# A change to a kernel

A Trainium2 kernel in raw Bass. Each change is traced through the code before it is run; then its result is given, and at the end why.

## The inputs

From the reference program:

~~~python
D_MODEL = 1024
BATCH = 1
SEQ = 512
DEPTH = 2
DN_HEADS = 4
DN_DK = 128
DN_DV = 128
DN_CONV = 4
DN_CHUNK = 64
DN_WIDTH = DN_HEADS * DN_DV
POOL_WINDOWS = (2, 4, 8, 16)
POOL_GROUP = 128
POOL_WIDTH = POOL_GROUP * len(POOL_WINDOWS)
SA_HEADS = 4
SA_HEAD_DIM = 128
SA_WIDTH = SA_HEADS * SA_HEAD_DIM
IDX_HEADS = 4
IDX_DIM = 64
TOPK_MAX = 256
Q_BLOCK = 128
ROPE_THETA = 10000.0
NORM_EPS = 1e-6
N_BRANCH = 3
BRANCH_WIDTH = 512
SPLIT_SIZES = (DN_WIDTH, DN_WIDTH, DN_WIDTH, DN_WIDTH, DN_HEADS, DN_HEADS,
               POOL_WIDTH, POOL_WIDTH,
               SA_WIDTH, SA_WIDTH, SA_WIDTH, SA_WIDTH, IDX_HEADS * IDX_DIM, IDX_DIM, IDX_HEADS,
               N_BRANCH * D_MODEL)
IN_WIDTH = sum(SPLIT_SIZES)
DEPTH_2 = 1
N_HEADS = 8
N_KV = 2
HEAD_DIM = 64
HPG = N_HEADS // N_KV
NSA_WIDTH = N_HEADS * HEAD_DIM
KV_WIDTH = N_KV * HEAD_DIM
ROPE_DIM = HEAD_DIM // 4
ROPE_THETA_2 = 500000.0
CMP_BLOCK = 32
CMP_STRIDE = 16
SLC_BLOCK = 64
N_SLC = 16
WINDOW = 512
def setup_inputs(seed=0):
    out = dict(first_inputs(seed))
    for name, value in second_inputs(seed + 1).items():
        if name != "x":
            out[name + "_2"] = value
    return out
def setup_inputs(seed=0):
    import zlib
    import numpy as np
    out = dict(_drawn_inputs(seed))
    spreads = {}
    factors = {'gate_b': 8.0,
     'dn_onorm': 5.524,
     'q_norm': 8.0,
     'k_norm': 8.0,
     'norm1_w_2': 8.0,
     'q_norm_w_2': 8.0,
     'k_norm_w_2': 21.816,
     'phi_k_pos_2': 64.0,
     'phi_v_pos_2': 194.68,
     'conv_b_2': 11.097,
     'lru_ba_2': 64.0,
     'lru_bx_2': 47.536,
     'norm2_w_2': 19.763}
    for name, (base, spread) in spreads.items():
        noise = np.random.default_rng([zlib.crc32(name.encode()), seed]).standard_normal(out[name].shape)
        drawn = base * np.exp(spread * noise) if base else spread * noise
        out[name] = jnp.asarray(drawn.astype(out[name].dtype))
    for name, factor in factors.items():
        out[name] = (out[name] * factor).astype(out[name].dtype)
    return out
~~~

## The kernel

This version passes the check below. Parts that the changes do not touch are left out, as marked.

~~~python
import math
from contextlib import ExitStack
import numpy as np
import concourse.bass as bass
from concourse import mybir
F32 = mybir.dt.float32
F32R = mybir.dt.float32r
ACT = mybir.ActivationFunctionType
ALU = mybir.AluOpType
AXX = mybir.AxisListType.X
T = 512
D = 1024
# ... lines 13 to 76 left out
def pack_units(I):
# ... lines 78 to 84 left out
    for n, key in enumerate(keys):
# ... lines 86 to 122 left out
        elif kind == "f2":
            _, q, d, a = key
# ... lines 125 to 130 left out
        self.at, self.parts, self.n = {}, [], 0
# ... lines 132 to 134 left out
        self.at[name] = (self.n, self.n + a.shape[1])
# ... lines 136 to 143 left out
def constants():
# ... lines 145 to 148 left out
    c.add("mean", np.full((128, 128), 1.0 / 128.0))
# ... lines 150 to 191 left out
def column_names():
    at, n = {}, 0
# ... lines 194 to 198 left out
    sizes += [("nrmA", 8), ("nrmB", 8), ("qn2", 1), ("kn2", 3), ("qswap2", 1), ("kswap2", 3), ("conv2", 32), ("convb", 8), ("ba", 8),
              ("bx", 8), ("lam", 8), ("posk", 16), ("posv", 16)]
    for name, k in sizes:
        at[name] = (n, n + k)
        n += k
    return at, n
def pack_columns(I):
    at, n = column_names()
# ... lines 207 to 230 left out
    put("conv2", I["conv_w_2"][0].reshape(4, 8, 128).transpose(2, 1, 0).reshape(128, 32))
# ... lines 232 to 236 left out
    put("posv", I["phi_v_pos_2"][0].reshape(16, 128).T)
    return c
class Nothing:
    def then_inc(self, sem, n=1):
# ... lines 241 to 260 stand in the diff
    "dve_sums": "acc acc2 f_sq f_t",
}
SEM_OF = {step: name for name, steps in SHARED.items() for step in steps.split()}
class Counts:
    def __init__(self, nc, stack):
        self.nc, self.stack, self.counting = nc, stack, True
# ... lines 267 to 279 left out
    def sig(self, name, *key, by=1):
        s = self.sem(name)
        if not name.startswith("free"):
            of = SEM_OF.get(name, name)
            self.n[of] = self.n.get(of, 0) + by
            if self.counting:
                assert (name, key) not in self.value, (name, key)
                self.value[(name, key)] = self.n[of]
        if self.counting:
            assert (name, key) not in self.used, (name, key)
            self.used.add((name, key))
        assert (name, key) in self.value, (name, key)
        return s, by
    def dma(self, name, *key):
        return self.sig(name, *key, by=16)
    def at(self, name, *key):
        return (None, 0) if self.counting else (self.sem(name), self.value[(name, key)])
# ... lines 297 to 304 left out
    def wait_ge(self, sem, value):
        if self.e is not None and self.passed.get(sem.name, 0) < value:
            self.passed[sem.name] = value
            self.e.wait_ge(sem, value)
    def dma(self, out, in_):
        return NOTHING if self.e is None else self.e.dma_start(out, in_)
class Vec(Lane):
    def tt(self, out, a, b, op):
        return NOTHING if self.e is None else self.e.tensor_tensor(out, a, b, op)
# ... lines 314 to 321 left out
    def cp(self, out, a):
        return NOTHING if self.e is None else self.e.tensor_copy(out, a)
# ... lines 324 to 331 left out
    def addred(self, out, a, b, scale, init, red, acc):
        return NOTHING if self.e is None else self.e.tensor_tensor_reduce(out, a, b, scale, init, ALU.add, red, acc)
# ... lines 334 to 337 left out
class Act(Lane):
    both = False
    def act(self, out, a, func, scale=1.0, bias=None, acc=None):
        if self.e is None:
            return NOTHING
        if func == ACT.Ln and not self.both:
            self.e.preload_act_table_set("natural_log_exp_and_others")
        if func in (ACT.Ln, ACT.Tanh):
            self.both = func == ACT.Ln
        kw = {}
        if bias is not None:
            kw["bias"] = bias
        if acc is not None:
            kw["accum_out"] = acc
        return self.e.activation(out, a, func, scale=scale, **kw)
    def cp(self, out, a):
        return NOTHING if self.e is None else self.e.activation(out, a, ACT.Copy)
# ... lines 355 to 359 left out
    def mm(self, out, lhsT, rhs, start, stop, share=False):
        return NOTHING if self.e is None else self.e.matmul(out, lhsT, rhs, start=start, stop=stop, skip_group_check=share)
# ... lines 362 to 367 left out
    for _ in main:
# ... lines 369 to 400 left out
    for _ in range(n):
# ... lines 402 to 409 left out
def build(nc, units, consts, tabA, tabB, cols, poolw, lruw, phi1, phi2, x_in, x_out, cpack, apack, bpack):
# ... lines 411 to 417 left out
    names, _ = column_names()
    ctx = ExitStack()
    bk = Counts(nc, ctx)
    sig, dma, at, nth = bk.sig, bk.dma, bk.at, bk.nth
# ... lines 422 to 486 left out
    def sb(name, shape, dt=F32, stack=ctx):
        return stack.enter_context(nc.sbuf_tensor(name, shape, dt))
    banks = [ctx.enter_context(nc.psum_tensor(f"bank{i}", [128, 512], F32)) for i in range(8)]
# ... lines 490 to 496 left out
    tmp = [sb(f"tmp{i}", [128, T]) for i in range(4)]
# ... lines 498 to 501 left out
    nacc, nr = sb("nacc", [128, T]), sb("nr", [128, T])
# ... lines 503 to 506 left out
    pad = [pads[:, i, :] for i in range(2)]
# ... lines 508 to 510 left out
    qk_d = nc.dram_tensor("qk", [128, 8, T], F32).ap()
# ... lines 512 to 517 left out
    layer = []
    for l in range(2):
        L = Tiles()
        layer.append(L)
        xstack.close()
        lay, dn, dtmp, p3, p4 = ExitStack(), ExitStack(), ExitStack(), ExitStack(), ExitStack()
        L.yA = sb(f"yA{l}", [128, 4, T], stack=lay)
        L.bias3 = sb(f"bias{l}", [128, 256 + 384 + 512], stack=lay)
        L.wi = sb(f"wi{l}", [128, 4, 4], stack=lay)
        L.qi, L.ki = sb(f"qi{l}", [128, 2, T], stack=dn), sb(f"ki{l}", [128, T], stack=dn)
        L.rw = sb(f"rw{l}", [128, T], stack=dn)
        L.tpc = sb(f"tpc{l}", [128, 2, 4, 4], stack=dn)
        L.gcol = sb(f"gcol{l}", [128, 2, 4, 4], stack=dn)
        L.egl = sb(f"egl{l}", [128, 4, 4], stack=dn)
        L.qf, L.kf, L.vf = [sb(f"{n}f{l}", [128, 4, T], stack=dn) for n in "qkv"]
        L.hb2 = sb(f"hb{l}", [128, 24], stack=dn)
        L.aT = sb(f"aT{l}", [128, 4, 4, 128], stack=dtmp)
        L.lT = sb(f"lT{l}", [128, 4, 4, 128], stack=dtmp)
        L.kd = L.lT
        L.ik, L.iks = [L.lT[:, c, :, :].rearrange("p a b -> p (a b)") for c in range(2)]
        L.X0 = sb(f"X0{l}", [128, 4, 4, 128], stack=dtmp)
        L.vn, L.Sx = L.X0[:, 0, :, :], [L.X0[:, 1 + i, :, :] for i in range(2)]
        L.XT0 = sb(f"XT0{l}", [128, 4, 4, 128], stack=dtmp)
        L.Y = [sb(f"Y{e}{l}", [128, T], stack=dtmp) for e in range(2)]
        L.ER = sb(f"ER{l}", [128, 4, T], stack=dtmp)
        L.E, L.R = [L.ER[:, e, :] for e in range(2)], [L.ER[:, 2 + e, :] for e in range(2)]
        kv = sb(f"kv{l}", [128, 4, T], stack=dtmp)
        L.kb, L.vb = [kv[:, e, :] for e in range(2)], [kv[:, 2 + e, :] for e in range(2)]
        L.M, L.inv = kv[:, 0:2, :].rearrange("p a (j i) -> p (a j) i", i=32), kv[:, 2:4, :]
        L.X, L.XT = L.inv[:, 0, :].rearrange("p (i c) -> p i c", c=16), L.inv[:, 1, :].rearrange("p (c i) -> p c i", i=32)
        L.aa4 = L.E + L.R
        L.aa4k = [L.aT[:, c, :, :].rearrange("p a b -> p (a b)") for c in range(4)]
        L.m8s = sb(f"m8s{l}", [128, 8], stack=dtmp)
        L.scs = sb(f"scs{l}", [128, T], stack=dtmp)
# ... lines 552 to 557 stand in the diff
        sb(f"dr_index{l}", [128, 3, T], stack=dr)
        L.rwr = sb(f"rwr{l}", [128, T], F32R, stack=dr)
# ... lines 560 to 565 stand in the diff
        lr.close()
        L.Lx = [sb(f"Lx{l}{i}", [128, T], stack=p3) for i in range(3)]
        L.qs, L.ks = [sb(f"{n}{l}", [128, 4, T], stack=p3) for n in ("qs", "ks")]
        sb(f"gapa{l}", [128, 80], stack=p3)
        L.acc = sb(f"acc{l}", [128, 8, T], stack=p3)
        L.cdg = sb(f"cdg{l}", [128, 128], stack=p3)
        L.pw = sb(f"pw{l}", [128, 4, 128], stack=p3)
        L.m8 = sb(f"m8{l}", [128, 16], stack=p3)
        L.st2 = sb(f"stat{l}", [128, 8], stack=p3)
        L.gt = [sb(f"gt{l}0", [128, T], stack=p3)]
        sb(f"gapy{l}", [128, 104], stack=p3)
        L.yh, L.yl = [sb(f"{n}{l}", [128, 4, T], F32R, stack=p3) for n in ("yh", "yl")]
        L.vs, L.zc = [sb(f"{n}{l}", [128, 4, T], stack=p3) for n in ("vs", "zc")]
        L.Px = sb(f"Px{l}", [128, 5 * 384], stack=p3)
# ... lines 580 to 582 left out
        L.mh, L.ml = [sb(f"{n}{l}", [128, 8, T], F32R, stack=p4) for n in ("mh", "ml")]
# ... lines 584 to 639 left out
    xcs, rr, ii, aa, gy = [lt[0], nacc], lt[1], lt[2], lt[3], nr
    kept_tiles = [kept4[:, i, :] for i in range(4)] + [nacc, nr, tmp[0], tmp[1]]
# ... lines 642 to 653 left out
    ident, ones, mean, blk, eps = C("ident"), C("ones"), C("mean"), C("blk"), C("eps")
# ... lines 655 to 672 left out
    def quad_done(b, *key):
        return done(*key, 3) if b == 3 else at("quad", *key, b)
    def pass_done(k, *key):
        return done(*key, k // 2) if k % 2 else at("pass", *key, k)
# ... lines 677 to 683 stand in the diff
        return 3 - j if j < 4 else 2 + j % 2
    def gelu_bank(c):
        return 1 + 6 * (c % 2)
    tile_of = {what: i for i, what in enumerate(rows_and_gates())}
    def gate_bank(j):
        return tile_of["gate", j] % 2 if j >= 4 else j
    def row_bank(c):
        return tile_of["row", c] % 2
# ... lines 692 to 697 left out
    def tensor_program(e):
# ... lines 699 to 706 left out
        def bank(b, *key):
            if held[b]:
                pe.wait_ge(*at(f"free{b}", *held[b]))
            held[b] = key
            bk.turn(f"free{b}", *key)
            return banks[b][:]
# ... lines 713 to 777 left out
        def norm(w, frees):
            def total():
                pe.wait_ge(*at("consts"))
                pe.wait_ge(*at("nacc", w, 7))
                pe.mm(bank(7, "norm", w), ones, nacc[:], True, True).then_inc(*sig("norm_mm", w))
# ... lines 783 to 787 left out
        def front1(l):
            for _ in tile(("small", l), 4, ("small", l), f"n{l}"):
                pass
            for c in range(12):
                for _ in tile(("p", l, 128 * c), 4 + (c + 1) % 4, ("conv", l, c), f"n{l}"):
                    pass
        def proj(l):
# ... lines 795 to 802 stand in the diff
                for kind, i in rows_and_gates():
                    if kind == "row":
                        yield tile(("p", l, 3080 + 128 * i), row_bank(i), ("qk", l, i), g), row(i)
                    else:
                        yield tile(gate_key(l, i), gate_bank(i), ("gate", l, i), g), idle(1)
            yield from lagged(jobs())
        def sums(b, x, name, *key):
            o = bank(b, name, *key)
            for c, q in enumerate(Q4):
                t = pe.mm(o[q, :], ones[:, 0:32], x[c][:], True, True)
            t.then_inc(*sig(f"{name}_mm", *key))
        def spread(mix, name, *key):
            pe.wait_ge(*at("spreadr"))
            pe.wait_ge(*at(f"{name}_mix", *key))
            for c, q in enumerate(Q4):
                t = pe.mm(bank(4 + c, f"{name}_row", *key, c), spreadr[q, 0:1].broadcast_to([32, 128]), mix[q, :], True, True)
            t.then_inc(*sig(f"{name}_up", *key))
# ... lines 820 to 827 left out
        def delta(l):
            L, aa4 = layer[l], layer[l].aa4
            yield
            pe.wait_ge(*at("dn_sq", l, 0, 3))
            sums(4, aa4, "dn", l, 0)
            pe.wait_ge(*at("dn_sq", l, 1, 3))
            sums(5, L.aa4k, "dn", l, 1)
            yield
            yield
            spread(L.mix[0], "dn", l, 0)
            yield
            spread(L.mix[1], "dn", l, 1)
            yield
            yield
            o = bank(4, "tp", l)
# ... lines 843 to 846 left out
            t.then_inc(*sig("tp", l))
            yield
            o = bank(5, "gl", l)
            pe.wait_ge(*at("free4", "tp", l))
            pe.mm(o[:, 0:16], ident[:, 127:128].broadcast_to([128, 128]), L.tpc[:, 0, :, :], True, True).then_inc(*sig("gl", l))
            yield
            for n in range(5):
                if n in (0, 2):
                    pe.wait_ge(*at("pick"))
                    pe.wait_ge(*at("g_mix", l))
                    for m in (n, n + 1):
                        pe.mm(bank(4 + m % 2, "G", l, m), spreadr[R1, 1 + m:2 + m].broadcast_to([8, 128]), L.gx[R1, :], True, True).then_inc(*sig("h_g", l, m))
                if n > 0:
# ... lines 860 to 864 left out
                    blocks(o7, kT, lambda i: kT[:, sq4(i)]).then_inc(*sig("h_kk", l, h))
                yield
            yield from idle(INVERSE)
            def head(h, e):
# ... lines 869 to 873 left out
                blocks(o, flat(L.lT), lambda i: L.X0[:, h, i, :]).then_inc(*sig("h_w", l, h))
# ... lines 875 to 880 left out
                t.then_inc(*sig("h_kv", l, h))
                yield
                for n in range(3):
# ... lines 884 to 890 left out
                    t.then_inc(*sig("h_r", l, h, n))
# ... lines 892 to 894 left out
                pe.wait_ge(*at("free7", "vt", l, h))
# ... lines 896 to 898 left out
                t.then_inc(*sig("h_uw", l, h))
# ... lines 900 to 902 left out
            for n in range(4):
                if n > 0:
                    o = bank(4, "vn", l, n)
                    pe.wait_ge(*at("free6", "w", l, 3))
                    pe.wait_ge(*at("free7", "S", l, n - 1))
                    for h in range(4):
                        t = pe.mm(o[:, sq4(h)], L.kf[:, h, sq4(n)], L.Sx[(n - 1) % 2][:, h, :], True, True)
                    t.then_inc(*sig("sc_w", l, n))
                yield
                pe.wait_ge(*(at("free4", "vn", l, n) if n > 0 else at("vn0", l)))
                if n < 3:
# ... lines 914 to 916 left out
                    t.then_inc(*sig("sc_s", l, n))
# ... lines 918 to 923 left out
                t.then_inc(*sig("sc_o", l, n))
                yield
        def select(l):
            L = layer[l]
            for b in range(1, 4):
                nk = 128 * (b + 1)
                yield from idle(SELECT[b - 1])
                for p in range(2):
                    pe.wait_ge(*at("ki", l))
                    pe.wait_ge(*at("qi", l, p))
                    for e in range(2):
                        r = slice(64 * e, 64 * e + 64)
                        t = pe.mm(bank(2 + e, "sel", l, b, 2 * p + e)[:, 0:nk], L.qi[r, p, sq4(b)], L.ki[r, 0:nk], True, True)
# ... lines 937 to 940 left out
        def front3(l):
            L, g = layer[l], f"n{l}"
            for j in range(4):
# ... lines 944 to 956 left out
                if j == 0:
                    pe.wait_ge(*at("on_sq", l, 3))
                    sums(4, L.aa4, "on", l)
                if j == 2:
                    spread_parts(L.mix, "on", l)
# ... lines 962 to 967 stand in the diff
                o = bank(2, "pm", l, i)
                pe.wait_ge(*at("free1", "pl", l, i))
                pe.wait_ge(*at("p3_in", l, "ks"))
                pe.mm(o, L.pw[:, i, :], tmp[(3 * i + 2) % 4][:], True, True).then_inc(*sig("pl_mm", l, i))
# ... lines 972 to 980 left out
        def merge(l, n):
            L = layer[l]
# ... lines 983 to 994 left out
        def sparse(l):
            L, u = layer[l], blocks4
            yield from idle(8)
            for n in range(len(u) + 4):
# ... lines 999 to 1010 left out
                    for i in range(b + 1):
                        t = pe.tr(o[:, sq4(i)], L.Lxr[(n - 2) % 3][:, sq4(i)], identr[:])
                    t.then_inc(*sig("sp_t", l, n - 2))
                if n < len(u):
# ... lines 1015 to 1021 stand in the diff
            g = f"m{w}"
            quad((key[0] + "q",) + key[1:], [("x", w, b) for b in range(4)], lambda k: at("hl", g, k), xh, xl)
            for m in range(4, 8):
                n = take(*key, m)
# ... lines 1026 to 1029 left out
        def proj2():
            def query(c):
                yield
                pe.wait_ge(*at("q2_sq", c))
                pe.mm(bank(4, "q2_mm", c), blk, tmp[c % 2][:], True, True).then_inc(*sig("q2_mm", c))
            def key(j):
                yield
                pe.wait_ge(*at("k2_sq", j))
                pe.mm(bank(5, "k2_mm", j), blk, tmp[2 + j][:], True, True).then_inc(*sig("k2_mm", j))
# ... lines 1039 to 1097 left out
        def lru():
            def gates(c):
# ... lines 1100 to 1103 left out
                pe.mm(o3, lw[c % 2][:, 1, :], xcs[c % 2][:], True, True).then_inc(*sig("lru_mm", c))
# ... lines 1105 to 1147 left out
        def nsa():
            yield from idle(2)
            pe.wait_ge(*at("kcr"))
            pe.wait_ge(*at("q2r", 3))
# ... lines 1152 to 1195 left out
            for n in range(len(u) + 3):
# ... lines 1197 to 1202 left out
                if n < len(u):
                    b, j, c, w = u[n]
                    nk = 128 * (b + 1)
                    pe.wait_ge(*at("k2r", 1))
# ... lines 1207 to 1259 left out
        for _ in proj2():
# ... lines 1261 to 1267 left out
    def scalar_program(e):
        ac = Act(e)
# ... lines 1270 to 1286 left out
        def rnorm(out, src, b, ln_key, name, *key, scale=1.0):
            ac.act(out, src, ACT.Ln, scale, eps).then_inc(*sig(f"free{b}", *ln_key))
            ac.wait_ge(*at(f"free{b}", *ln_key))
            ac.act(out, out, ACT.Exp, -0.5).then_inc(*sig(name, *key))
        def raw_high(w, k):
            ac.act(raw[w][0][:, k, :], xts[w][:, k, :], ACT.Identity, K(norm_of[w], k), 0.0).then_inc(*sig("xh", w, k))
        def square(w, k):
            x = xts[w][:, k, :]
            if k == 0:
                ac.act(norm_sum(w)[:], x, ACT.Square, D ** -0.5).then_inc(*sig("sq", w, 0))
            else:
                if k > 4:
                    ac.wait_ge(*at("nacc", w, k - 4))
                ac.act(tmp[k % 4][:], x, ACT.Square, D ** -0.5).then_inc(*sig("sq", w, k))
        def norm(w):
            key, g = quads[w], feeds[w]
            rooted, split_k = False, 0
            for j in range(5):
# ... lines 1305 to 1308 left out
                if not rooted and 2 * j >= turn_of[w]:
                    ac.wait_ge(*at("norm_mm", w))
                    ac.act(nr[:], banks[7][:], ACT.Ln, 1.0, eps).then_inc(*sig("free7", "norm", w))
                    ac.wait_ge(*at("free7", "norm", w))
                    ac.act(banks[7][:], nr[:], ACT.Exp, -0.5).then_inc(*sig("nrb", w))
                    ac.act(nr[:], nr[:], ACT.Exp, -0.5).then_inc(*sig("nr", w))
# ... lines 1315 to 1324 left out
        def gate(l, j):
            n, m, g, b = (1, 0, 2)[j // 8], j % 8, gate_at(j), gate_bank(j)
            bias = layer[l].hb2[:, 8 * n + m:8 * n + m + 1]
# ... lines 1328 to 1332 left out
        def front1(l):
            L = layer[l]
# ... lines 1335 to 1338 left out
            for c in range(12):
# ... lines 1340 to 1345 left out
                else:
                    ac.wait_ge(*at("conv_v", l, c - 2, 4))
                ac.act(cv[:], banks[b][:], ACT.Identity, K(f"conv{l}", 4 * c + 3), 0.0).then_inc(*sig("conv_0", l, c))
# ... lines 1349 to 1355 left out
                ac.act(th[:], cv[:], ACT.Tanh, 0.5).then_inc(*sig("conv_th", l, c))
                if c >= 4:
                    f, h = c // 4 - 1, c % 4
                    ac.wait_ge(*at("conv_v", l, c - 4, 4))
                    ac.act((L.aa4, L.aa4k)[f][h][:], (L.qf, L.kf)[f][:, h, :], ACT.Square, 0.5).then_inc(*sig("dn_sq", l, f, h))
        def proj(l):
            def index_q(c):
                x = row_tiles(c)[0]
                if c == 0:
                    ac.wait_ge(*at("conv_v", l, 11, 4))
                ac.wait_ge(*done("p", l, 5128 + 128 * c))
# ... lines 1367 to 1373 stand in the diff
                else:
# ... lines 1375 to 1384 stand in the diff
                ac.wait_ge(*(at("conv_v", l, 11, 4) if j < 6 else at(f"spill{gate_at(j)}", "gate", l, j - 2)))
                gate(l, j)
                yield
            def jobs():
# ... lines 1389 to 1396 left out
        def delta(l):
            L, aa4 = layer[l], layer[l].aa4
            ac.wait_ge(*at("hb2", l))
            yield
            for f in range(2):
                ac.wait_ge(*at("dn_mm", l, f))
                rnorm(aa4[f][:], banks[4 + f][:], 4 + f, ("dn", l, f), "dn_r", l, f)
# ... lines 1404 to 1414 left out
            ac.wait_ge(*at("gl", l))
            ac.act(L.egl[:].rearrange("p b c -> p (b c)"), banks[5][:, 0:16], ACT.Exp).then_inc(*sig("egl", l))
            ac.wait_ge(*at("free5", "gl", l))
# ... lines 1418 to 1420 left out
            for n in range(5):
                if n < 4:
                    e = n % 2
                    ac.wait_ge(*at("h_g", l, n))
# ... lines 1425 to 1444 left out
            def head(h, e):
                s = 4 + e
                ac.wait_ge(*at("h_w", l, h))
# ... lines 1448 to 1451 left out
                ac.wait_ge(*at("h_kv", l, h))
                ac.act(L.vb[e], banks[7][:], ACT.Copy, 0.5).then_inc(*sig("free7", "vt", l, h))
# ... lines 1454 to 1457 left out
                ac.wait_ge(*at("h_uw", l, h))
# ... lines 1459 to 1463 left out
            for n in range(4):
                yield
                ac.wait_ge(*at("sc_o", l, n))
                ac.cp(L.yA[:, :, sq4(n)], f4(banks[5 + n % 2][:])).then_inc(*sig(f"free{5 + n % 2}", "yA", l, n))
                ac.wait_ge(*at(f"free{5 + n % 2}", "yA", l, n))
                ac.act(L.ER[:, :, sq4(n)], L.yA[:, :, sq4(n)], ACT.Square).then_inc(*sig("on_sq", l, n))
# ... lines 1470 to 1483 left out
        def pair(l, n, c, src):
            ac.cp(layer[l].yh[:, c, :], src).then_inc(*sig("yh", l, n, c))
        def front3(l):
            L = layer[l]
            for j in range(4):
                take("v", l, j)
                if j == 1:
                    ac.wait_ge(*at("on_mm", l))
# ... lines 1492 to 1499 left out
            for c in range(4):
                yield from tile(("p", l, 4616 + 128 * c))
                ac.wait_ge(*done("p", l, 4616 + 128 * c))
                ac.wait_ge(*(at(f"spill{c}", "qk", l, 6 + c) if c < 2 else at(f"spill{c}", "gate", l, 20 + c)))
# ... lines 1504 to 1513 left out
            def pooled(g):
                ac.wait_ge(*done("p", l, 2056 + 128 * g))
                u = tmp[(3 * g + 2) % 4]
                if g > 0:
                    ac.wait_ge(*at("pl_mm", l, g - 1))
                ac.cp(u[:], banks[1][:]).then_inc(*sig("free1", "pl", l, g))
                yield
                ac.wait_ge(*(at("free2", "pm", l, g - 1) if g > 0 else at("qk_o", l, 7)))
                ac.wait_ge(*at("pl_mm", l, g))
                ac.cp(pad[0][:, 16:16 + T], banks[2][:]).then_inc(*sig("pl_p", l, g))
# ... lines 1524 to 1526 left out
            def gated(c):
                b = c % 2
                ac.wait_ge(*done("p", l, 1536 + 128 * c))
                ac.wait_ge(*((at("yl", l, 1, 3) if c == 0 else at("pl_mm", l, 3)) if c < 2 else at("yAg", l, c - 2)))
# ... lines 1531 to 1543 left out
        def merge(l, n):
            for mp in range(4):
                take("br", l, n, mp)
                for j in range(2):
# ... lines 1548 to 1552 left out
                    if n == 0 and (mp, j) == (3, 1):
                        for c in range(3):
                            ac.wait_ge(*read(l, 0, c))
                            ac.wait_ge(*at("free7", "C", l, c))
# ... lines 1557 to 1587 left out
        def headnorm(x, a, width, sq, mm, b, r):
            ac.act(a[:, 0:width], x, ACT.Square, 0.125).then_inc(*sig(*sq))
# ... lines 1590 to 1736 left out
        def nsa():
# ... lines 1738 to 1742 left out
            for n in range(len(u) + 3):
# ... lines 1744 to 1747 left out
                if n - 3 in ends2 and ends2[n - 3][1] == 1:
                    b = ends2[n - 3][0]
                    ac.wait_ge(*at("ns_o", b, 1))
                    ac.cp(onT[:, :, sq4(b)], f4(banks[7][:])).then_inc(*sig("free7", "yo", b))
# ... lines 1752 to 1771 left out
            for c in range(4):
                ac.wait_ge(*done("lup", 7))
                ac.wait_ge(*at("free7", "yo", 3))
# ... lines 1775 to 1783 left out
        def ffn():
            for n, part, jobs, at_edge in slots():
# ... lines 1786 to 1808 left out
                if part is not None and part[0] == 3:
                    _, d, i = part
# ... lines 1811 to 1840 left out
        for l in range(2):
# ... lines 1842 to 1846 left out
            ac.wait_ge(*at("free7", "C", l, 3))
            pair(l, 2, 3, layer[l].zc[:, 3, :])
            for _ in merge(l, 2):
# ... lines 1850 to 1858 left out
        for _ in proj2():
# ... lines 1860 to 1866 left out
    def vector_program(e):
        dv = Vec(e)
# ... lines 1869 to 1871 left out
        def square(w, k):
            if k > 0:
                dv.wait_ge(*at("sq", w, k))
                if k > 1:
                    dv.wait_ge(*at("nacc", w, k - 1))
                a = norm_sum(w)
                dv.tt(nacc[:] if k == 7 else a[:], a[:], tmp[k % 4][:], ALU.add).then_inc(*sig("nacc", w, k))
# ... lines 1879 to 1881 left out
        def norm(w):
# ... lines 1883 to 1892 left out
            dv.wait_ge(*at("nr", w))
# ... lines 1894 to 1896 left out
        def rope(out, src, rotated, s1, cos, sin, free, name, *key):
            dv.tt(s1, rotated, sin, ALU.mult).then_inc(*sig(*free))
            dv.tt(out, src, cos, ALU.mult).then_inc(*sig("rope", name, *key))
            dv.wait_ge(*at(*free))
            dv.wait_ge(*at("rope", name, *key))
            dv.tt(out, out, s1, ALU.add).then_inc(*sig(name, *key))
        def index(out, x, xs, swapped, name, *key):
            dv.wait_ge(*swapped)
            dv.tt(out, x[:], TA("cosI"), ALU.mult).then_inc(*sig("rope", name, *key, 0))
            dv.tt(xs, xs, TA("sinI"), ALU.mult).then_inc(*sig("rope", name, *key, 1))
            dv.wait_ge(*at("rope", name, *key, 1))
            dv.tt(out, out, xs, ALU.add).then_inc(*sig(name, *key))
        def front1(l):
            L = layer[l]
            a, b = names[f"gateb{l}"]
            dv.ts(L.hb2[:], col[:, a:b], 0.5, ALU.mult).then_inc(*sig("hb2", l))
            for j in range(4):
                dv.wait_ge(*low(f"n{l}", 7 - j))
                dv.wait_ge(*quad_done(j, "gq", l))
                dv.tt(tmp[3 - j][:], banks[j][:], nr[:], ALU.mult).then_inc(*sig(f"free{j}", "gate", l, j))
            dv.set(L.rw[:], 0.0).then_inc(*sig("rw0", l))
            def small(c):
# ... lines 1919 to 1925 left out
                if c == 5:
                    dv.wait_ge(*at("tab", "A"))
                    index(L.ki[:], L.ik, L.iks, at("swapik", l, 4), "ki", l)
            for c in range(12):
                b = 4 + (c + 1) % 4
                cv, th = conv_tiles(c)
                dv.wait_ge(*at("conv_0", l, c))
                for i in range(1, 4):
                    if i > 1:
                        dv.wait_ge(*at("conv_v", l, c, i - 1))
                    t = dv.stt(cv[:, i:T], banks[b][:, 0:T - i], K(f"conv{l}", 4 * c + 3 - i), cv[:, i:T], ALU.mult, ALU.add)
                    t.then_inc(*(sig("conv_v", l, c, i) if i < 3 else sig(f"free{b}", "conv", l, c)))
                small(c)
                dv.wait_ge(*at("conv_th", l, c))
                dv.stt((L.qf, L.kf, L.vf)[c // 4][:, c % 4, :], th[:], 1.0, cv[:], ALU.add, ALU.mult).then_inc(*sig("conv_v", l, c, 4))
        def proj(l):
            L = layer[l]
            dv.wait_ge(*at("hb", ("in", 0)[l], 7))
            if l == 1:
# ... lines 1945 to 1956 stand in the diff
                dv.wait_ge(*at("qk_sq", l, c))
                dv.stt(x[:], x[:], K(f"{w}n{l}"), TA("cosA"), ALU.mult, ALU.mult).then_inc(*sig("qk_n", l, c, 0))
# ... lines 1959 to 1968 stand in the diff
                for kind, i in rows_and_gates():
                    yield idle(1), row(i) if kind == "row" else idle(1)
            yield from lagged(jobs())
        def mixed(mix, x, name, *key):
            dv.wait_ge(*at(f"{name}_hi", *key))
            dv.stt(mix[:], mix[:].bitcast(F32), C("later"), x[:], ALU.mult, ALU.subtract).then_inc(*sig(f"{name}_mix", *key))
        def delta(l):
            L, aa4 = layer[l], layer[l].aa4
            yield
            for m in range(2):
                mixed(L.mix[m], aa4[m], "dn", l, m)
            for f in range(2):
# ... lines 1981 to 1983 left out
                dv.wait_ge(*at("dn_up", l, f))
# ... lines 1985 to 1987 left out
                if f == 0:
# ... lines 1989 to 1998 left out
                    dv.cp(L.gx[R1, :], L.rw[R1, :]).then_inc(*sig("g_hi", l))
                    dv.wait_ge(*at("g_hi", l))
                    dv.stt(L.gx[R1, :], L.gx[R1, :].bitcast(F32), C("second")[R1, :], L.rw[R1, :], ALU.mult, ALU.subtract).then_inc(*sig("g_mix", l))
# ... lines 2002 to 2005 left out
            dv.wait_ge(*at("tp", l))
            dv.cp(gc, bv[:, :, 32:36])
            dv.cp(beta, bv[:, :, 0:4])
            dv.cp(L.wi[:], bv[:, :, 68:72]).then_inc(*sig("free4", "tp", l))
            yield
            dv.wait_ge(*at("egl", l))
            dv.wait_ge(*at("free4", "tp", l))
            dv.tt(L.gcol[:, 1, :, :], f4(banks[5][:, 0:16]), gc, ALU.subtract).then_inc(*sig("free5", "gl", l))
# ... lines 2014 to 2016 left out
            for n in range(5):
                if n < 4:
                    s, E = 4 + n % 2, f4(L.E[n % 2][:])
                    dv.wait_ge(*at("h_eg", l, n))
                    if n > 1:
                        dv.wait_ge(*at("free7", "l", l, n - 2))
# ... lines 2023 to 2025 left out
                if n > 0:
# ... lines 2027 to 2030 left out
                    dv.wait_ge(*at("h_kk", l, h))
# ... lines 2032 to 2041 left out
            dv.wait_ge(*at("free7", "l", l, 3))
# ... lines 2043 to 2059 left out
            def head(h, e):
# ... lines 2061 to 2064 left out
                dv.wait_ge(*at("h_kv", l, h))
                dv.wait_ge(*at("gcol", l))
                if h > 1:
                    dv.wait_ge(*at("h_uw", l, h - 2))
# ... lines 2069 to 2071 left out
                for n in range(3):
                    dv.wait_ge(*at("h_r", l, h, n))
# ... lines 2074 to 2082 left out
            for n in range(4):
# ... lines 2084 to 2087 left out
                else:
                    dv.wait_ge(*at("sc_w", l, n))
                    dv.tt(L.vn, u4[:, :, n, :], f4(banks[4][:]), ALU.subtract).then_inc(*sig("free4", "vn", l, n))
                yield
                if n == 0:
                    dv.wait_ge(*at("sc_s", l, n))
                    dv.cp(L.Sx[0], f4(banks[7][:])).then_inc(*sig("free7", "S", l, n))
                elif n < 3:
                    S = L.Sx[n % 2]
                    dv.wait_ge(*at("sc_o", l, n - 1))
                    dv.wait_ge(*at("free7", "S", l, n - 1))
                    dv.tt(S, L.Sx[(n - 1) % 2], L.egl[:, n, :].unsqueeze(2).broadcast_to([128, 4, 128]), ALU.mult).then_inc(*sig("sc_e", l, n))
                    dv.wait_ge(*at("sc_s", l, n))
                    dv.wait_ge(*at("sc_e", l, n))
                    dv.tt(S, S, f4(banks[7][:]), ALU.add).then_inc(*sig("free7", "S", l, n))
                yield
        def select(l):
            L = layer[l]
            m8, sc = L.m8s[:], L.scs
            for b in range(1, 4):
# ... lines 2108 to 2110 left out
                for h in range(4):
                    o = banks[2 + h % 2][:, 0:nk]
                    dv.wait_ge(*at("sel_r", l, b, h))
                    if h == 0:
                        dv.wait_ge(*at("free4", "tp", l))
# ... lines 2116 to 2139 left out
        def front3(l):
            L = layer[l]
            yield from idle(3)
            dv.wait_ge(*at("on_up", l))
            dv.wait_ge(*at("hn", l))
            for c in range(4):
                dv.stt(L.yA[:, c, :], L.yA[:, c, :], colx[:, 1:2], banks[4 + c][:], ALU.mult, ALU.mult).then_inc(*sig(f"free{4 + c}", "on_row", l, c))
            yield
            for c in range(4):
                yield
# ... lines 2150 to 2155 stand in the diff
                twice_silu(tmp[3 * g % 4][:], tmp[(3 * g + 1) % 4], 0, "pg", l, g)
                yield
            def pooled(g):
                z = tmp[3 * g % 4]
                m8 = L.m8[:]
                if g == 0:
                    dv.wait_ge(*at("qk_o", l, 7))
                    dv.set(pad[0][:, 0:16], 0.0)
                    dv.set(pad[1][:, 0:16], 0.0).then_inc(*sig("pl_v", l, "zero"))
                    dv.wait_ge(*at("pl_v", l, "zero"))
                yield
                dv.wait_ge(*at("pl_p", l, g))
                a, b = pad
# ... lines 2169 to 2189 left out
            def gated(c):
                z, th, b = tmp[2 * c % 4], tmp[(2 * c + 1) % 4], c % 2
                dv.wait_ge(*at("ga_a", l, c))
# ... lines 2193 to 2205 left out
        def split(l, n, c, src):
            L = layer[l]
            dv.wait_ge(*at("yh", l, n, c))
            dv.tt(L.yl[:, c, :], src, L.yh[:, c, :].bitcast(F32), ALU.subtract).then_inc(*sig("yl", l, n, c))
        def merge(l, n):
            L = layer[l]
# ... lines 2212 to 2232 left out
        def sparse(l):
            L, u = layer[l], blocks4
            yield from idle(8)
            for n in range(len(u) + 4):
                if n >= 7 and n % 4 == 3:
                    h = u[n - 4][0]
                    dv.wait_ge(*at("sp_o", l, h))
                    dv.stt(L.zc[:, h, :], L.zc[:, h, :], 0.5, banks[7][:], ALU.mult, ALU.mult).then_inc(*sig("free7", "C", l, h))
                if n < len(u):
# ... lines 2242 to 2246 left out
                    dv.wait_ge(*(at("p3_in", l, "ks") if b == 0 else at("sel", l, b)))
# ... lines 2248 to 2267 left out
        def proj2():
            dv.wait_ge(*at("tab", "B"))
            for c in range(4):
                dv.wait_ge(*quad_done(c, "q2q"))
                dv.tt(lt[c][:], banks[c][:], nr[:], ALU.mult).then_inc(*sig(f"free{c}", "q2", c))
# ... lines 2273 to 2334 left out
        def lru():
            def recurrence(c):
                xc, g2, b = xcs[c % 2], tmp[(2 * c + 1) % 4], gelu_bank(c)
                dv.wait_ge(*at("gelu_a", c, 2))
                if c > 0:
                    dv.wait_ge(*at("rec_v", c - 1, 5))
                dv.stt(gy[:], g2[:], 1.0, banks[b][:], ALU.add, ALU.mult).then_inc(*sig(f"free{b}", "g1", c))
                dv.wait_ge(*at("free3", "ii", c))
                dv.stt(ii[:], ii[:], 1.0, xc[:], ALU.add, ALU.mult).then_inc(*sig("rec_v", c, 0))
                yield
                dv.wait_ge(*at("rec_a", c, 2))
                dv.stt(rr[:], xc[:], 1.0, rr[:], ALU.add, ALU.mult).then_inc(*sig("rec_v", c, 1))
                dv.wait_ge(*at("rec_v", c, 1))
                dv.ts(rr[:], rr[:], 1e-18, ALU.max).then_inc(*sig("rec_v", c, 2))
                yield
                dv.wait_ge(*at("rec_a", c, 4))
                dv.stt(ii[:], ii[:], 0.5, rr[:], ALU.mult, ALU.mult).then_inc(*sig("rec_v", c, 3))
                dv.wait_ge(*at("rec_v", c, 3))
                dv.scan(xc[:], aa[:], ii[:], 0.0).then_inc(*sig("rec_v", c, 4))
                dv.wait_ge(*at("rec_v", c, 4))
                dv.stt(xc[:], xc[:], 0.5, gy[:], ALU.mult, ALU.mult).then_inc(*sig("rec_v", c, 5))
                yield
            prev = iter(())
            for c in range(8):
# ... lines 2359 to 2361 left out
                dv.wait_ge(*at("conv2_0", c))
                for i in range(1, 4):
                    if i > 1:
                        dv.wait_ge(*at("conv2", c, i - 1))
                    t = dv.stt(xc[:, i:T], banks[0][:, 0:T - i], K("conv2", 4 * c + 3 - i), xc[:, i:T], ALU.mult, ALU.add)
                    t.then_inc(*(sig("conv2", c, i) if i < 3 else sig("free0", "xc", c)))
# ... lines 2368 to 2389 left out
        def nsa():
# ... lines 2391 to 2419 left out
            for n in range(len(u) + 3):
                if n < len(u):
                    b, j, c, w = u[n]
                    nk, i = 128 * (b + 1), 64 + 8 * (n % 3)
                    sums = stc[:, i + 4:i + 4 + 2 * w].rearrange("p (g k) -> p g k", g=2)
# ... lines 2425 to 2472 left out
        def weight_sum(n):
            if n >= n_units or keys[n][0] != "f2" or keys[n][3] not in (1, 2, 4, 5):
                return
            _, q, d, i = keys[n]
# ... lines 2477 to 2502 left out
        def hidden(q, t):
            k, r, s = t // 2, tmp[t % 4], f_scratch(q, t // 2)
            b = hidden_bank(q, t)
            if q == 0 and t < 4:
                dv.wait_ge(*low("nB", 4 + t))
                dv.wait_ge(*quad_done(t, "f1q"))
                dv.stt(r[:], banks[t][:], 0.0, nr[:], ALU.max, ALU.mult).then_inc(*sig(f"free{t}", "f1", 0, t))
# ... lines 2510 to 2549 left out
        dv.set(pad[1][:], 0.0).then_inc(*sig("warm"))
        dv.wait_ge(*at("warm"))
        dv.ts(spreadr[:, 0:1], pad[1][:, 0:1], -1.0 / 16.0, ALU.add).then_inc(*sig("spreadr"))
# ... lines 2553 to 2593 left out
        for _ in proj2():
# ... lines 2595 to 2601 left out
    def pool_program(e):
# ... lines 2603 to 2616 left out
        def take(count=1):
            for _ in range(count):
# ... lines 2619 to 2636 left out
        def delta(l):
            L = layer[l]
# ... lines 2639 to 2642 left out
            for n in range(5):
                if n > 0:
                    h = n - 1
                    gp.wait_ge(*at("h_eg", l, h))
                    gp.wait_ge(*at("h_kk", l, h))
                    gp.tt(L.qf[:, h, :], L.qf[:, h, :], L.Y[h % 2][:], ALU.mult).then_inc(*sig("h_qg", l, h))
                yield
        def lru():
            def parts(c):
                xc = xcs[c % 2]
                gp.wait_ge(*at("rec_v", c, 5))
# ... lines 2654 to 2674 left out
        for l in range(2):
            norm(("in", 0)[l])
            take(13)
            def jobs():
                for _ in range(30):
# ... lines 2680 to 2682 left out
            L = layer[l]
# ... lines 2684 to 2692 left out
    def sync_program(e):
        sp = Lane(e)
# ... lines 2695 to 2703 left out
        def take(count=1):
            for _ in range(count):
# ... lines 2706 to 2709 left out
            yield
        def proj(l):
            def swap(out, x, n, name, *key):
                for a in range(0, 128, 2 * n):
# ... lines 2714 to 2725 stand in the diff
                sp.wait_ge(*at("qk_o", l, c))
                sp.dma(qk_d[:, c, :], row_tiles(c)[0][:]).then_inc(*dma(f"spill{c % 2}", "qk", l, c))
            def gate(j):
                sp.wait_ge(*at(f"free{gate_bank(j)}", "gate", l, j))
# ... lines 2730 to 2737 left out
        def delta(l):
            L = layer[l]
            yield from idle(10)
            for f in range(2):
                yield
                sp.wait_ge(*at("free7", "l", l, 2 * f + 1))
# ... lines 2744 to 2764 left out
        def gates(l, i):
            if i < 24:
# ... lines 2767 to 2769 left out
                sp.dma(layer[l].gt[i % 3][:], gates_d[order[i]]).then_inc(*dma(f"gt{i % 3}", l, i))
# ... lines 2771 to 2815 left out
        def lru():
            for c in range(8):
# ... lines 2818 to 2822 left out
                if c + 2 < 8:
                    sp.wait_ge(*at("lru_mm", c))
# ... lines 2825 to 2843 left out
        for l in range(2):
            L = layer[l]
# ... lines 2846 to 2862 left out
            sp.wait_ge(*at("free7", "on_row", l, 3))
            sp.wait_ge(*at("sel", l, 3))
            for g in range(2):
                sp.wait_ge(*at(f"spill{g}", "qk", l, 6 + g))
# ... lines 2867 to 2873 stand in the diff
            take(4 + 12)
            for n in range(3):
                for mp in range(4):
                    take()
# ... lines 2878 to 2885 left out
            sp.wait_ge(*at("free7", "x", l, 7))
# ... lines 2887 to 2890 left out
        for _ in proj2():
# ... lines 2892 to 2905 left out
    with nc.Block() as block:
        @block.sync
        def _(e):
            sync_program(e)
        @block.tensor
        def _(e):
            tensor_program(e)
        @block.vector
        def _(e):
            vector_program(e)
        @block.scalar
        def _(e):
            scalar_program(e)
        @block.gpsimd
        def _(e):
# ... lines 2921 to 2946 left out
~~~

## The check

Each version is built for the chip and then run in the instruction-level simulator with its race detector on. The run must end, and the outputs must be finite and agree with the reference within bounds. A version can fail by a data race, a semaphore race, a deadlock, NaN or inf, wrong values, a read of memory that it has not written, or a refusal by the build. The simulator fills memory that was never written with NaN and refuses most reads of bytes that still belong to an earlier tile.

## Change 1, to the kernel above

~~~diff
--- before.py
+++ after.py
@@ -241,20 +241,20 @@
         return self
 NOTHING = Nothing()
 SHARED = {
-    "pe_heads": "dn_mm tp gl h_g h_kk dn_up on_up h_w h_kv h_r h_uw sc_w sc_s sc_o on_mm",
-    "pe_rows": "norm_mm qk_mean q2_mm k2_mm pl_mm lru_mm",
+    "pe_heads": "dn_mm tp gl h_g h_kk dn_up on_up qk_up h_w h_kv h_r h_uw sc_w sc_s sc_o on_mm",
+    "pe_rows": "norm_mm qk_mm q2_mm k2_mm pl_mm lru_mm",
     "pe_attend": "sel_mm sp_s sp_t sp_o ns_s ns_t ns_o cm_s cm_t",
     "pe_compress": "ph_mm c_tr c_out ck_mm",
     "pe_tiles": "vtok vtok2 br nup",
     "act_small": "small_a lam_a",
     "act_heads": "dn_hi on_hi dn_sq dn_r on_sq on_r egl gexp h_eg h_dt h_vb h_xt",
-    "act_rows": "pl_p qk_sq qk_r q2_sq q2_r k2_sq k2_r conv_0 conv2_0 conv_th zc_a pl_a ga_a gelu_a rec_a",
+    "act_rows": "pl_p qk_sq qk_r qk_hi q2_sq q2_r k2_sq k2_r conv_0 conv2_0 conv_th zc_a pl_a ga_a gelu_a rec_a",
     "act_attend": "sel_r sp_e ns_e cm_e gs_a",
     "act_compress": "cg_a ck_sq ck_r",
     "pool_zero": "vcz0 sC0",
     "dve_small": "spreadr colx identr pick rw0 hb2 small_v hn gcol lam kz0 gs",
     "dve_heads": "dn_mix g_hi g_mix h_e h_n h_k vn0 sc_e inv",
-    "dve_rows": "qi ki qk_n qk_o q2_n q2r k2_n k2r rope conv_v conv2 gelu rec_v",
+    "dve_rows": "qi ki qk_n qk_o qk_mix q2_n q2r k2_n k2r rope conv_v conv2 gelu rec_v",
     "dve_attend": "top sel sp_r sp_n ns_r ns_n cm_v cm_n",
     "dve_pool": "pl_v pl_m pl_u pl_z yAg",
     "dve_compress": "cz cg ck_n kcr",
@@ -552,6 +552,7 @@
         L.cdiag = sb(f"cdiag{l}", [128, 128], stack=dtmp)
         L.mix = [sb(f"mix{f}{l}", [128, T], F32R, stack=dtmp) for f in range(2)]
         L.gx = sb(f"gx{l}", [128, T], F32R, stack=dtmp)
+        L.rmix = [L.gx, sb(f"rmix{l}", [128, T], F32R, stack=dtmp)]
         dtmp.close()
         dn.close()
         dr = ExitStack()
@@ -560,6 +561,8 @@
         sb(f"dr_small{l}", [128, 80], stack=dr)
         sb(f"dr_q{l}", [128, 4, T], stack=dr)
         L.kfr, L.vfr = [sb(f"{n}fr{l}", [128, 4, T], F32R, stack=dr) for n in "kv"]
+        sb(f"dr_heads{l}", [128, 24 + 13 * 1024 + 8 + 640], stack=dr)
+        L.sq = [nacc, nr] + [sb(f"rsq{i}{l}", [128, T], stack=dr) for i in range(2)]
         dr.close()
         lr = ExitStack()
         L.Lxr = [sb(f"Lxr{l}{i}", [128, T], F32R, stack=lr) for i in range(3)]
@@ -677,7 +680,7 @@
     def norm_sum(w):
         return banks[5] if w == "in" else nacc
     def row_tiles(c):
-        return tmp[c % 2], pad[c % 2][:, 16:16 + T], (nacc, nr)[c % 2]
+        return tmp[c % 2], pad[c % 2][:, 16:16 + T]
     def conv_tiles(c):
         return tmp[2 - 2 * (c % 2)], tmp[3 - 2 * (c % 2)]
     def gate_at(j):
@@ -795,8 +798,9 @@
             g = f"n{l}"
             def row(c):
                 yield
-                pe.wait_ge(*at("qk_sq", l, c))
-                pe.mm(bank(3, "qk_mean", l, c), mean, row_tiles(c)[2][:], True, True).then_inc(*sig("qk_mean", l, c))
+                if c % 4 == 3:
+                    pe.wait_ge(*at("qk_sq", l, c))
+                    sums(3, layer[l].sq, "qk", l, c // 4)
             def jobs():
                 for c in range(2):
                     yield tile(("p", l, 5128 + 128 * c), c, ("iq", l, c), g), idle(1)
@@ -962,6 +966,8 @@
                 yield
             for c in range(4):
                 yield from tile(("p", l, 4616 + 128 * c), c, ("zc", l, c), g)
+                if c % 2 == 1:
+                    spread(L.rmix[c // 2], "qk", l, c // 2)
                 yield
             def pooled(i):
                 yield
@@ -1015,7 +1021,7 @@
                     h, b = u[n]
                     nk = 128 * (b + 1)
                     o = bank(4 + n % 3, "sp_s", l, n)
-                    pe.wait_ge(*at("p3_in", l, "ks"))
+                    pe.wait_ge(*at("free7", "qk_row", l, 1, 3))
                     pe.mm(o[:, 0:nk], L.qs[:, h, sq4(b)], L.ks[:, h, 0:nk], True, True).then_inc(*sig("sp_s", l, n))
                 yield
         def out(key, w, xh, xl):
@@ -1367,7 +1373,7 @@
                 ac.cp(x[:], banks[c][:]).then_inc(*sig(f"free{c}", "iq", l, c))
                 yield
             def row(c):
-                b, (x, _, x2) = row_bank(c), row_tiles(c)
+                L, b, f, x = layer[l], row_bank(c), c // 4, row_tiles(c)[0]
                 ac.wait_ge(*done("p", l, 3080 + 128 * c))
                 if c < 2:
                     ac.wait_ge(*at("qi", l, c))
@@ -1375,10 +1381,19 @@
                     ac.wait_ge(*at(f"spill{c % 2}", "qk", l, c - 2))
                 ac.cp(x[:], banks[b][:]).then_inc(*sig(f"free{b}", "qk", l, c))
                 ac.wait_ge(*at(f"free{b}", "qk", l, c))
-                ac.act(x2[:], x[:], ACT.Square).then_inc(*sig("qk_sq", l, c))
-                yield
-                ac.wait_ge(*at("qk_mean", l, c))
-                rnorm(x2[:], banks[3][:], 3, ("qk_mean", l, c), "qk_r", l, c)
+                if c == 2:
+                    ac.wait_ge(*at("dn_up", l, 1))
+                if c == 4:
+                    ac.wait_ge(*at("qk_mix", l, 0))
+                ac.act(L.sq[c % 4][:], x[:], ACT.Square).then_inc(*sig("qk_sq", l, c))
+                yield
+                if c % 4 == 3:
+                    ac.wait_ge(*at("qk_mm", l, f))
+                    rnorm(nacc[:], banks[3][:], 3, ("qk", l, f), "qk_r", l, f, scale=1.0 / 128.0)
+                    ac.wait_ge(*at("qk_r", l, f))
+                    if f == 0:
+                        ac.wait_ge(*at("h_g", l, 3))
+                    ac.cp(L.rmix[f][:], nacc[:]).then_inc(*sig("qk_hi", l, f))
                 yield
             def gate_of(j):
                 ac.wait_ge(*done(*gate_key(l, j)))
@@ -1945,12 +1960,12 @@
                 dv.wait_ge(*at("kept_x", 0))
             dv.wait_ge(*at("tab", "A"))
             def index_q(c):
-                x, xs, _ = row_tiles(c)
+                x, xs = row_tiles(c)
                 yield
                 yield
                 index(L.qi[:, c, :], x, xs, at(f"swap{c}", "iq", l, 96), "qi", l, c)
             def row(c):
-                x, xs, x2 = row_tiles(c)
+                x, xs = row_tiles(c)
                 w = "q" if c < 4 else "k"
                 yield
                 dv.wait_ge(*at(f"swap{c % 2}", "qk", l, c, 64))
@@ -1959,10 +1974,10 @@
                 dv.stt(xs, xs, K(f"{w}swap{l}"), TA("sinA"), ALU.mult, ALU.mult).then_inc(*sig("qk_n", l, c, 1))
                 yield
                 dv.wait_ge(*at("qk_n", l, c, 1))
-                dv.tt(x[:], x[:], xs, ALU.add).then_inc(*sig("qk_n", l, c, 2))
-                dv.wait_ge(*at("qk_n", l, c, 2))
-                dv.wait_ge(*at("qk_r", l, c))
-                dv.tt(x[:], x[:], x2[:], ALU.mult).then_inc(*sig("qk_o", l, c))
+                dv.tt(x[:], x[:], xs, ALU.add).then_inc(*sig("qk_o", l, c))
+                if c % 4 == 3:
+                    yield
+                    mixed(layer[l].rmix[c // 4], nacc, "qk", l, c // 4)
             def jobs():
                 for c in range(2):
                     yield idle(1), index_q(c)
@@ -2150,6 +2165,13 @@
                 dv.wait_ge(*at("zc_a", l, c))
                 dv.wait_ge(*at("free7", "on_row", l, 3))
                 twice_silu(L.zc[:, c, :], tmp[c], c, "zc", l, c)
+                if c >= 2:
+                    f = c - 2
+                    dv.wait_ge(*at("qk_up", l, f))
+                    dv.wait_ge(*(at("p3_in", l, "ks") if f else at("qs_in", l)))
+                    for h in range(4):
+                        x = (L.qs, L.ks)[f][:, h, :]
+                        dv.tt(x, x, banks[4 + h][:], ALU.mult).then_inc(*sig(f"free{4 + h}", "qk_row", l, f, h))
                 yield
             def gate_of(g):
                 dv.wait_ge(*at("pl_a", l, g))
@@ -2714,12 +2736,12 @@
                     sp.dma(out[a:a + n, :], x[a + n:a + 2 * n, :]).then_inc(*dma(name, *key, a))
                     sp.dma(out[a + n:a + 2 * n, :], x[a:a + n, :]).then_inc(*dma(name, *key, a + n))
             def index_q(c):
-                x, xs, _ = row_tiles(c)
+                x, xs = row_tiles(c)
                 sp.wait_ge(*at(f"free{c}", "iq", l, c))
                 swap(xs, x, 32, f"swap{c}", "iq", l)
                 yield
             def row(c):
-                x, xs, _ = row_tiles(c)
+                x, xs = row_tiles(c)
                 sp.wait_ge(*at(f"free{row_bank(c)}", "qk", l, c))
                 swap(xs, x, 64, f"swap{c % 2}", "qk", l, c)
                 yield from idle(7)
@@ -2867,7 +2889,7 @@
                 sp.wait_ge(*at(f"spill{2 + g}", "gate", l, 22 + g))
             sp.dma(L.pw[:], poolw[l]).then_inc(*dma("p3_in", l, "pw"))
             sp.dma(L.cdg[:], cd_d[:, 384:512]).then_inc(*dma("p3_in", l, "cdg"))
-            sp.dma(L.qs[:], qk_d[:, 0:4, :]).then_inc(*dma("p3_in", l, "qs"))
+            sp.dma(L.qs[:], qk_d[:, 0:4, :]).then_inc(*dma("qs_in", l))
             sp.dma(L.ks[:], qk_d[:, 4:8, :]).then_inc(*dma("p3_in", l, "ks"))
             for i in range(3):
                 gates(l, i)
~~~

### Trace

1. Hunks in order.
- SHARED: `qk_mean` becomes `qk_mm`; `qk_up`, `qk_hi` and `qk_mix` join one PE, one ACT and one DVE semaphore.
- `L.rmix = [L.gx, rmix1]`: one new 2 KiB F32R tile at the end of `dtmp`.
- `dr_heads` padding, then `L.sq = [nacc, nr, rsq0, rsq1]`.
- `row_tiles` loses its third tile.
- PE `row`: `sums(3, L.sq, "qk", l, c//4)` on every fourth row.
- PE `front3`: two `spread`s into banks 4 to 7.
- PE `sparse`: waits on `free7` `qk_row`.
- ACT `row`: squares into `L.sq[c % 4]`, one `rnorm` per four rows, then a copy to `rmix`.
- DVE `row`: no multiply by the norm; `mixed` after rows 3 and 7.
- DVE `front3`: in-place multiply of `qs`/`ks` by banks 4 to 7.
- SP: three-tile unpacks removed; the `qs` load gets its own semaphore `qs_in`.

2. Where do rsq0 and rsq1 land? Element offsets from the start of `dn`: qi/ki end at 1536, rw at 2048, tpc+gcol+egl (32+32+16) at 2128, qf/kf/vf at 8272, hb2 at 8296. Then aT, lT, X0, XT0 take 8192, Y 1024, ER 2048, kv 2048: 13312 = 13·1024, ending at 21608. m8s adds 8; scs 512 + cdiag 128 = 640, ending at 22256. `dr` starts 1536+512+80+2048+4096 = 8272, then adds 24+13312+8+640 = 13984, also 22256. So rsq0 is exactly mix0 and rsq1 exactly mix1; gx is 23280..23792 and rmix1 23792..24304.

3. Does the square of row 2 destroy a live mix? PE reads both mixes in the two `dn` spreads. ACT does `if c == 2: ac.wait_ge(*at("dn_up", l, 1))`, the later of the two. The DVE writes of mix precede `dn_mix`, for which PE waited. Row 3 follows on the same queue. Covered.

4. Second trip, c = 4..7. c=4 writes nacc: its readers are the f=0 sums (`qk_mm` was awaited), the ACT copy, and DVE `mixed`, closed by `at("qk_mix", l, 0)`. c=5 writes nr, c=6 and 7 write rsq: PE was their only reader, behind `qk_mm` f=0. After c=7 the rsq tiles serve `on` as mix0 and mix1. `on_hi` comes after `on_mm`, and PE matmuls complete in program order, so the f=1 sums are over.

5. Is rmix[0] = gx free? PE reads gx for m=0..3. ACT waits `h_g`(l,3) before copying. The DVE writes to gx (`g_hi`, `g_mix`) precede those reads. That memory is free.

6. Arithmetic. Before: a matmul by `mean` (1/128), then Ln+eps, Exp(-0.5). Now `ones[:, 0:32]` gives a plain sum per 32-partition quarter, and `scale=1.0/128.0` enters before eps in Ln. Quarter c holds head c, as c%4 indexes `sq`. `mixed` and `spread` rebuild high plus low part per quarter, and bank 4+h gets head h in all 128 partitions. The factor depends on the token only, so it commutes with the rope half swap and the per-row weights. Same value up to rounding.

7. Bank 3 keys. `sums` takes `bank(3, "qk", l, f)`; `rnorm` signals `free3` with ("qk", l, f). Row tiles use ("qk", l, c) on `free0`/`free1` only, so the assertion sees different names. The four matmuls write disjoint quadrants; the Trainium skill's PSUM page says `first_mm` clears bits per bank and quadrant, so all four survive.

8. DVE row without the removed waits. `qk_r` is gone since the norm is no longer used there. `x` is overwritten only after `qk_sq` and the swap. The add waits for `qk_n` 1, which follows `qk_n` 0 on the same counter. `qk_o` then guards the spill.

9. Banks 4 to 7 in `front3`. Order per bank: on_row, qk_row f=0, qk_row f=1, then sp_s or a later user. PE keys ("qk_row", l, f, c) match the DVE `sig(f"free{4 + h}", "qk_row", l, f, h)`. DVE waits `qk_up` f. PE's f=1 spread needs DVE's f=0 frees at zc c=2, needing `zc_a` 2, whose tile PE issued earlier. No cycle there. The DVE operands are one SBUF and one PSUM, legal.

10. The loads. `qs_in` counts only its own DMA, so its 16 means fully landed. `p3_in` now holds pw, cdg, ks; its "ks" value is 48 for l=0, all three. Hence f=0 waits `qs_in`, f=1 waits `p3_in` ks. Sparse waits the last DVE write, `free7` ("qk_row", l, 1, 3), which DVE's FIFO puts after the other seven, and those follow both loads. PE `pm` still waits `p3_in` ks for pw.

11. Do the new waits deadlock? Pool's loop of 30 matches 2 index + 8 row + 20 gate jobs, suggesting about one job per slot. `dn_up` 1 stands near PE delta slot 4 and `h_g` 3 near slot 10. Rows are spread over 28 jobs, so row 2 near slot 9 and the end of row 3 near 14 would fall after them. The row order and weave are left out, so this is an estimate. `mixed` comes one slot after row 3's add; with rows some three or four apart it fits row 4's square.

12. Can `sp_s` be issued before the f=1 spread? That would hang: PE would await DVE, which awaits a later PE instruction. Sparse starts after `idle(8)`; the zc loop shows two yields per c on DVE, eight slots. Whether the idle counts from zc or from the start of `front3` is left out. ACT's requirement that C of heads 0 to 2 be ready at the end of merge 0, and head 3 only for branch 2, fits a later start, not an early one.

13. Are rmix tiles overwritten before `spread`? Visible p3 tiles end at Px, offset 21200; mix, gx and rmix1 lie above 22256. Lines 580-582 are left out; two further gate tiles would end at 22224, still below. nacc's last DVE read is `qk_mix` 1, and the next norm is far later. The 2 KiB growth cannot be summed.

14. Weighing: each visible reuse has its wait. The riskiest new access is PE's read of `qs`/`ks` in sparse, closed by `at("free7", "qk_row", l, 1, 3)`; the riskiest ordering is that same wait against hidden slots. A pass is expected, with deadlock as the leftover risk.

Verdict before the run: it passes the check (chance of passing: 75 in 100).

### Result

The version passed the check. It also gave the right result on a Trainium2 chip.

## Why change 1 passed

A near version failed with a semaphore race:

~~~text
SemaphoreRace: DVE (I-12211) waits for semaphore $191 s_p3_in >= 48, which can be met by SP (I-305) (incremented it to 16), SP (I-306) (incremented it to 32), SP (I-307) (incremented it to 48) and also by SP (I-306) (incremented it to 32), SP (I-307) (incremented it to 48), SP (I-308) (incremented it to 64): on hardware the wait may pass after either.
~~~

From that version to this one:

~~~diff
--- before.py
+++ after.py
@@ -2169,5 +2169,5 @@
                     f = c - 2
                     dv.wait_ge(*at("qk_up", l, f))
-                    dv.wait_ge(*at("p3_in", l, ("qs", "ks")[f]))
+                    dv.wait_ge(*(at("p3_in", l, "ks") if f else at("qs_in", l)))
                     for h in range(4):
                         x = (L.qs, L.ks)[f][:, h, :]
@@ -2890,5 +2890,5 @@
             sp.dma(L.pw[:], poolw[l]).then_inc(*dma("p3_in", l, "pw"))
             sp.dma(L.cdg[:], cd_d[:, 384:512]).then_inc(*dma("p3_in", l, "cdg"))
-            sp.dma(L.qs[:], qk_d[:, 0:4, :]).then_inc(*dma("p3_in", l, "qs"))
+            sp.dma(L.qs[:], qk_d[:, 0:4, :]).then_inc(*dma("qs_in", l))
             sp.dma(L.ks[:], qk_d[:, 4:8, :]).then_inc(*dma("p3_in", l, "ks"))
             for i in range(3):
~~~

The easiest place to break is the new in-place multiply of `L.qs` in `front3`, which needs one of four loads to have landed. The semaphore rule comes from the message, and the Trainium skill's DMA page agrees: each load raises its count in engine-by-engine steps, and a later load's steps can fill an earlier threshold.

In the near version `pw`, `cdg`, `qs` and `ks` all raised `s_p3_in`, and DVE waited for 48 before touching `qs`. The message says SP (I-305, I-306, I-307) or SP (I-306, I-307, I-308) can meet that wait. Those are likely the loads in printed order, so the threshold could pass while one of the first three was unfinished.

Here `sp.dma(L.qs[:], qk_d[:, 0:4, :]).then_inc(*dma("qs_in", l))` gives `qs` its own count, where layer 0's 16 is this one load. `p3_in` keeps three loads, and every printed wait on it names "ks", the last: 48 in layer 0, 96 in layer 1, which is every increment issued so far. No subset can meet either. `at("p3_in", l, "ks") if f else at("qs_in", l)` picks the matching count.

On PE, `sparse` no longer waits on the loads directly. It waits for `free7` "qk_row" f=1, h=3, the last multiply, and DVE reached that only after both load waits. DVE's own `sparse` still waits for `p3_in` "ks" when `b == 0`.

The trace in hindsight. The forecast was right. Step 10 decided it: `qs_in` counts a single DMA, and the `p3_in` "ks" value of 48 needs all three remaining loads. That is exactly what the near version lacked, though step 14 named the `sparse` read and not this wait as the riskiest. The recount agrees: rsq0 and mix0 both start at element 22256, and `Px` ends at 21200. Steps 11 and 12 rested on left-out slot schedules and step 13 partly on left-out lines 580-582. The completed run settles the deadlock doubts of 11 and 12 for this build, and the build settles whether the 2 KiB fits.

To carry over. When a change adds a wait for one DMA of a group sharing a semaphore, check whether every increment that the threshold does not count is ordered after the wait or after the increments that it counts; if one is ordered after neither, a separate semaphore, a wait for the whole group or such an order can prove that DMA landed.
